# A change to a kernel

A Trainium2 kernel in raw Bass. Each change is traced through the code before it is run; then its result is given, and at the end why.

## The inputs

From the reference program:

~~~python
D_MODEL = 1024
BATCH = 1
SEQ = 256
DEPTH = 2
ATTN_HEADS = 8
HEAD_DIM = 64
ATTN_WIDTH = ATTN_HEADS * HEAD_DIM
LRU_BLOCKS = 8
LRU_BLOCK_W = 64
LRU_WIDTH = LRU_BLOCKS * LRU_BLOCK_W
MIX_WIDTH = ATTN_WIDTH + LRU_WIDTH
IN_COLS = 3 * ATTN_WIDTH + 2 * LRU_WIDTH
DILATED_PAIRS = ((128, 1), (512, 4), (2048, 16))
Q_BLOCK = 128
ROT_DIM = HEAD_DIM // 4
ROPE_THETA = 500000.0
ATTN_SCALE = 1.0 / math.sqrt(HEAD_DIM)
NEG_INF = -1e30
CONV_W = 4
LRU_C = 8.0
D_FF = 3584
N_EXPERTS = 8
TOP_K = 2
N_DENSE = (DEPTH + 1) // 2
N_MOE = DEPTH // 2
RMS_EPS = 1e-6
kernel_name = "hymba_dilated_rglru_moe_trunk"
_drawn_inputs = setup_inputs
def setup_inputs(seed: int = 0) -> dict:
    key = jax.random.key(seed)
    ks = jax.random.split(key, 26)
    f32 = jnp.float32
    def nrm(k, shape, fan_in):
        return jax.random.normal(k, shape, f32) * (fan_in ** -0.5)
    def gain(k, shape):
        return 1.0 + 0.02 * jax.random.normal(k, shape, f32)
    x = jax.random.normal(ks[0], (BATCH, SEQ, D_MODEL), f32)
    offset = jax.random.randint(ks[1], (BATCH, 1), 0, 4096, dtype=jnp.int32)
    positions = (offset + jnp.arange(SEQ, dtype=jnp.int32)[None, :]).astype(jnp.int32)
    u = jax.random.uniform(ks[2], (DEPTH, LRU_WIDTH), f32, 0.9, 0.999)
    a0 = u ** (1.0 / LRU_C)
    lru_lambda = jnp.log(a0) - jnp.log1p(-a0)
    return {
        "x": x,
        "positions": positions,
        "pre_mix_g": gain(ks[3], (DEPTH, D_MODEL)),
        "w_in": nrm(ks[4], (DEPTH, D_MODEL, IN_COLS), D_MODEL),
        "conv_w": nrm(ks[5], (DEPTH, CONV_W, LRU_WIDTH), CONV_W),
        "conv_b": 0.02 * jax.random.normal(ks[6], (DEPTH, LRU_WIDTH), f32),
        "w_rgate": nrm(ks[7], (DEPTH, LRU_BLOCKS, LRU_BLOCK_W, LRU_BLOCK_W), LRU_BLOCK_W),
        "b_rgate": 0.02 * jax.random.normal(ks[8], (DEPTH, LRU_WIDTH), f32),
        "w_igate": nrm(ks[9], (DEPTH, LRU_BLOCKS, LRU_BLOCK_W, LRU_BLOCK_W), LRU_BLOCK_W),
        "b_igate": 0.02 * jax.random.normal(ks[10], (DEPTH, LRU_WIDTH), f32),
        "lru_lambda": lru_lambda,
        "attn_out_g": gain(ks[11], (DEPTH, ATTN_WIDTH)),
        "lru_out_g": gain(ks[12], (DEPTH, LRU_WIDTH)),
        "w_out": nrm(ks[13], (DEPTH, MIX_WIDTH, D_MODEL), MIX_WIDTH),
        "post_mix_g": gain(ks[14], (DEPTH, D_MODEL)),
        "pre_ffn_g": gain(ks[15], (DEPTH, D_MODEL)),
        "post_ffn_g": gain(ks[16], (DEPTH, D_MODEL)),
        "dense_w_gate": nrm(ks[17], (N_DENSE, D_MODEL, D_FF), D_MODEL),
        "dense_w_up": nrm(ks[18], (N_DENSE, D_MODEL, D_FF), D_MODEL),
        "dense_w_down": nrm(ks[19], (N_DENSE, D_FF, D_MODEL), D_FF),
        "router_w": nrm(ks[20], (N_MOE, D_MODEL, N_EXPERTS), D_MODEL),
        "moe_w_gate": nrm(ks[21], (N_MOE, N_EXPERTS, D_MODEL, D_FF), D_MODEL),
        "moe_w_up": nrm(ks[22], (N_MOE, N_EXPERTS, D_MODEL, D_FF), D_MODEL),
        "moe_w_down": nrm(ks[23], (N_MOE, N_EXPERTS, D_FF, D_MODEL), D_FF),
    }
def setup_inputs(seed=0):
    import zlib
    import numpy as np
    out = dict(_drawn_inputs(seed))
    spreads = {}
    factors = {'b_rgate': 8.0, 'b_igate': 8.0}
    for name, (base, spread) in spreads.items():
        noise = np.random.default_rng([zlib.crc32(name.encode()), seed]).standard_normal(out[name].shape)
        drawn = base * np.exp(spread * noise) if base else spread * noise
        out[name] = __import__('jax').numpy.asarray(drawn.astype(out[name].dtype))
    for name, factor in factors.items():
        out[name] = (out[name] * factor).astype(out[name].dtype)
    return out
~~~

## The kernel

This version passes the check below. Parts that the changes do not touch are left out, as marked.

~~~python
from contextlib import ExitStack
import math
import numpy as np
import concourse.bass as bass
from concourse import mybir
F32 = mybir.dt.float32
F32R = mybir.dt.float32r
I32 = mybir.dt.int32
ALU = mybir.AluOpType
ACT = mybir.ActivationFunctionType
AX_X = mybir.AxisListType.X
P = 128
T = 256
TT = T // P
D = 1024
DK = D // P
LAYERS = 2
HEADS, DH = 8, 64
# ... lines 19 to 29 left out
UCOLS = 2048
HCOLS = UCOLS // 2
RING = 7
AHEAD = 7
FC = UCOLS // DK
NCH = FF // FC
FPC = FC // P
EC = 512
ENC = FF // EC
ETC = EC // P
C = 128
# ... lines 41 to 52 left out
def expert_units():
    def two(kind, c):
# ... lines 55 to 62 left out
PRE = []
# ... lines 64 to 70 left out
PRE_AT = {u: n for n, u in enumerate(PRE)}
# ... lines 72 to 108 left out
PRE_MIX, ATTN, POST_MIX, PRE_FFN, POST_FFN = range(5)
# ... lines 110 to 121 left out
def build(nc, x, positions, consts, params, gains, attn_gains, gate_blocks, in_units, out_units,
          dense_gate, dense_up, dense_down, moe_gate, moe_up, moe_down, out):
    with ExitStack() as ctx:
        def sb(name, shape, dt=F32):
            return ctx.enter_context(nc.sbuf_tensor(name, shape, dt))
        def sem(name):
            return ctx.enter_context(nc.semaphore(name))
# ... lines 129 to 202 left out
        silu = flat(lru_a).rearrange("p (a c) -> p a c", a=2)
        prod = flat(lru_b).rearrange("p (a c) -> p a c", a=2)
# ... lines 205 to 208 left out
        gate_sum = flat(lru_d)[:, 0:FPC * T].rearrange("p (f t) -> p f t", f=FPC)
        rows_in = hn[:, 0, :]
        hT_hi, hT_lo = hT_both[:, :, 0, :], hT_both[:, :, 1, :]
# ... lines 212 to 214 left out
        psum = ctx.enter_context(nc.psum_tensor("psum", [P, 8, 512], F32))
        ps = [psum[:, i, :] for i in range(8)]
# ... lines 217 to 238 left out
        lo_ready = sem("lo_ready")
        half_done = sem("half_done")
# ... lines 241 to 245 left out
        hT_hi_ready = sem("hT_hi_ready")
        hT_ready = sem("hT_ready")
# ... lines 248 to 287 left out
        mixA_hi = sem("mixA_hi")
# ... lines 289 to 293 left out
        gate_copied = sem("gate_copied")
        up_copied = sem("up_copied")
        gate_summed = sem("gate_summed")
# ... lines 297 to 326 left out
        tok_hi_ready = sem("tok_hi_ready")
        tok_ready = sem("tok_ready")
# ... lines 329 to 341 left out
        def _(sync):
# ... lines 343 to 364 left out
            def item_loads(item, expert, final=False):
                for n, (kind, c, i) in enumerate(EXPERT_UNITS):
                    sync.wait_ge(lo_ready, item * (2 * NEU) + 2 * (NPRE + n - RING + 1))
                    sync.dma_start(ring[:, (NPRE + n) % RING, :],
                                   source_e[kind][expert, 2 * c + i]).then_inc(unit_loaded[(NPRE + n) % RING], 16)
                    if (kind, c, i) == ("gate", 4, 0) and not final:
                        sync.wait_ge(scattered, 16 * 2 * TT)
                        sync.wait_ge(gathered, item * 2 + 2)
                        sync.dma_start(rows_in, x_items[item + 1]).then_inc(rows_loaded, 16)
# ... lines 374 to 388 left out
        def _(pool):
            pool.wait_ge(std_ready, stat(0, PRE_FFN, TT - 1) + 1)
            pool.memset(flat(lru_g), 0.0).then_inc(rows_zero, 1)
            pool.wait_ge(std_ready, stat(1, PRE_FFN, TT - 1) + 1)
# ... lines 393 to 406 left out
            pool.wait_ge(gain_loaded, 16 * 2 * LAYERS)
# ... lines 408 to 410 left out
            pool.tensor_tensor(hn[:, 1, 512:D], qk[:, 1, 512:D], gain[:, 1, 512:D], ALU.mult).then_inc(y_gained, 1)
        @block.tensor
        def _(pe):
            def product(dst, stationary, moving, start, stop):
                s_hi, s_lo = stationary
                m_hi, m_lo = moving
# ... lines 417 to 422 stand in the diff
                              start=True, stop=True)
            def half_at(h):
                return w_hi[:, h % AHEAD, :], w_lo[:, h % AHEAD, :]
            def cols(w, lo, n, width):
                return lambda k: tuple(v[:, k * width + lo:k * width + lo + n] for v in w)
            def hT(k, a=0, b=T):
                return hT_hi[:, k, a:b], hT_lo[:, k, a:b]
            def turn_rows_of(n, tt):
                for half in range(2):
                    pe.wait_ge(hn_ready, 2 * (TT * n + tt) + half + 1)
                    for k in range(4):
                        kk = 4 * half + k
                        mm = pe.transpose(ps[2 * tt + half][:, k * P:(k + 1) * P],
                                          hn[:, tt, kk * P:(kk + 1) * P], ident)
                    mm.then_inc(norm_tr, 1)
            def norm_head(n):
                if n == 0:
                    pe.wait_ge(cleared, 2)
                    warm(5, 6)
                    pe.wait_ge(ident_loaded, 16)
# ... lines 443 to 448 stand in the diff
                for s in range(2):
                    pe.wait_ge(lo_ready, 2 * n + s + 1)
                    for j in range(2):
                        w = cols(half_at(2 * n + s), j * P, P, FC)
                        for k in range(4):
                            mm = product(ps[bank + j][:, 0:T], w(k), hT(4 * s + k),
                                         start=(s == 0 and k == 0), stop=(s == 1 and k == 3))
                    mm.then_inc(half_done, 1)
# ... lines 457 to 465 left out
            def channels_in_parts(n, bank):
                for s in range(2):
                    pe.wait_ge(lo_ready, 2 * n + s + 1)
                    for j in range(2):
                        w = cols(half_at(2 * n + s), j * P, P, FC)
                        high_weights(bank + j, w, s)
                        mm = low_weights(bank + j, w, s)
                    mm.then_inc(half_done, 1)
            def tokens(n, bank, i, s, tiles=range(TT)):
                if 0 in tiles:
                    pe.wait_ge(lo_ready, 2 * n + s + 1)
                w = cols(half_at(2 * n + s), 0, EC, EC)
                for tt in tiles:
                    for k in range(2):
                        kk = 4 * i + 2 * s + k
                        mm = product(ps[bank + tt], hT(kk, tt * P, (tt + 1) * P), w(k),
# ... lines 482 to 487 stand in the diff
                if layer == 0:
                    warm(2, 4)
# ... lines 490 to 510 stand in the diff
                pe.wait_ge(qk_evac, 2 * layer + 1)
                channels(first + 5, 6)
                pe.wait_ge(u_evac, 2 * (layer + 1))
                for h in range(2):
# ... lines 515 to 533 left out
                def values(n, at, s, tt):
                    if tt == 0:
                        pe.wait_ge(lo_ready, 2 * n + s + 1)
# ... lines 537 to 540 left out
                    if tt == TT - 1:
                        mm.then_inc(half_done, 1)
# ... lines 543 to 554 left out
                def scores(h):
# ... lines 556 to 560 left out
                    for i in range(2):
                        rows, half, t = slice(i * DH, (i + 1) * DH), h // 4, h // 2
# ... lines 563 to 591 left out
                def project(n, s, k, tt, halves=range(2)):
                    if tt == 0 and 0 in halves:
                        pe.wait_ge(lo_ready, 2 * n + s + 1)
                    for half in halves:
                        w = cols(half_at(2 * n + s), half * 512, 512, D)(0)
                        mm = product(ps[2 + 2 * tt + half], hT(k, tt * P, (tt + 1) * P), w,
                                     start=(k == LJ), stop=(k == LJ - 1))
                    if tt == TT - 1 and 1 in halves:
                        mm.then_inc(half_done, 1)
                    return mm
# ... lines 602 to 629 left out
                def turn_out(tt):
                    pe.wait_ge(on_ready, TT * layer + tt + 1)
                    for k in range(LJ):
                        mm = pe.transpose(ps[tt][:, k * P:(k + 1) * P], o_at[:, tt, k * P:(k + 1) * P], ident)
                    mm.then_inc(o_tr, 1)
# ... lines 635 to 643 stand in the diff
                        if tt == 0 or half == 0:
                            mm.then_inc(part_done, 1)
            def last_two(n):
                def piece(back, s, tt, halves=range(2)):
                    c, h = NCH - 1 - back, 2 * (n - back) + s
                    if tt == 0 and 0 in halves:
                        pe.wait_ge(act_ready, c + 1)
                        pe.wait_ge(lo_ready, h + 1)
                    f = FPC * (c % 2) + s
                    a = (act_hi[:, f, tt * P:(tt + 1) * P], act_lo[:, f, tt * P:(tt + 1) * P])
                    for half in halves:
                        w = cols(half_at(h), half * 512, 512, D)(0)
                        mm = product(ps[2 + 2 * tt + half], a, w, start=False, stop=(back == 0 and s == 1))
                    return mm
                piece(1, 0, 0)
                piece(1, 1, 0)
                piece(1, 0, 1).then_inc(half_done, 1)
                for half in range(2):
                    piece(0, 0, 0, (half,))
                    piece(0, 1, 0, (half,)).then_inc(part_done, 1)
                piece(1, 1, 1).then_inc(half_done, 1)
                piece(0, 0, 1, (0,))
                piece(0, 1, 1, (0,)).then_inc(part_done, 1)
                piece(0, 0, 1, (1,)).then_inc(half_done, 1)
                piece(0, 1, 1, (1,)).then_inc(half_done, 1)
            def first_chunk():
# ... lines 670 to 690 stand in the diff
                    for tt in range(TT):
                        at = f * T + tt * P
                        mm = pe.transpose(ps[2][:, at:at + P], prod[:, 0, tt * FC + f * P:tt * FC + (f + 1) * P], ident)
                mm.then_inc(prod0_tr, 1)
            def dense():
                first_chunk()
                for n, (kind, c) in enumerate(DENSE_UNITS):
                    if c == 0 and kind != "down":
                        continue
                    n += PRE_AT[("gate", 0, 0)]
                    bank = 6 if kind == "up" else 0
                    if kind == "gate" and c == 1:
                        pe.wait_ge(silu_ready, 1)
                    if kind == "gate" and c >= 2:
                        pe.wait_ge(gate_summed, c - 1)
                    if kind == "up" and c == 1:
                        turn_first_chunk()
                    if kind == "up":
                        pe.wait_ge(prod_ready, c)
# ... lines 710 to 716 left out
                    for s in range(2):
                        pe.wait_ge(lo_ready, 2 * n + s + 1)
# ... lines 719 to 731 left out
                        mm.then_inc(half_done, 1)
# ... lines 733 to 735 left out
            def logits_of(tt):
                t = slice(tt * P, (tt + 1) * P)
                for k in range(DK):
                    if k % 4 == 0:
                        norm_wait(1, PRE_FFN, k // 4, tt)
# ... lines 741 to 779 left out
            def turn_rows(b, bank):
                for k in range(4):
                    mm = pe.transpose(ps[bank][:, k * C:(k + 1) * C], rows_in[:, (4 * b + k) * P:(4 * b + k + 1) * P],
# ... lines 783 to 786 left out
            def expert_item(item, final):
                def turn_prod(c):
                    pe.wait_ge(prod_ready, item * ENC + (NCH + c + 1))
                    for f in range(ETC):
                        mm = pe.transpose(ps[6][:, f * C:(f + 1) * C], prod[:, c % 2, f * P:(f + 1) * P], ident)
# ... lines 792 to 798 stand in the diff
                        pe.wait_ge(pick_g_ready, 1)
                        for tt in range(TT):
                            mm = pe.transpose(ps[7][:, tt * P:(tt + 1) * P], pick_g[:, tt, :], ident)
                        mm.then_inc(pick_tr, 1)
                    if (kind, c, i) == ("down", ENC - 2, 1):
                        if not final:
                            pe.wait_ge(rows_loaded, item * 16 + 16)
# ... lines 806 to 808 left out
                    if kind == "down" and i == 0:
                        pe.wait_ge(act_ready, item * ENC + (NCH + c + 1))
                    if final and (kind, c, i) == ("down", ENC - 1, 1):
                        h = 2 * (NPRE + n)
                        pe.wait_ge(lo_ready, item * (2 * NEU) + (h + 2))
                        for half in range(2):
                            for s in range(2):
                                f, at = 2 + s, slice((c % 2) * P, (c % 2 + 1) * P)
                                mm = product(ps[4 + half], (act_hi[:, f, at], act_lo[:, f, at]),
                                             cols(half_at(h + s), half * 512, 512, D)(0), start=False, stop=(s == 1))
                            if half == 0:
                                mm.then_inc(down0_done, 1)
                        mm.then_inc(half_done, 2)
                        continue
                    for s in range(2):
                        h = 2 * (NPRE + n) + s
                        pe.wait_ge(lo_ready, item * (2 * NEU) + (h + 1))
                        if kind == "down":
                            f = 2 * i + s
                            a = (act_hi[:, f, (c % 2) * P:(c % 2 + 1) * P], act_lo[:, f, (c % 2) * P:(c % 2 + 1) * P])
                            for half in range(2):
# ... lines 830 to 835 stand in the diff
                                kk = 4 * i + 2 * s + k
                                mm = product(ps[2 * (c % 2) + (kind == "up")], hT(kk, 0, C), w(k),
                                             start=(kk == 0), stop=(kk == DK - 1))
                        mm.then_inc(half_done, 1)
            with pe.Fori(0, extras + (EXPERTS - 1)) as item:
                expert_item(item, False)
# ... lines 842 to 851 left out
        def _(act):
# ... lines 853 to 872 left out
            def split_hi(h, item=None):
# ... lines 874 to 881 left out
                if h >= AHEAD:
                    act.wait_ge(half_done, done)
                act.activation(w_hi[:, h % AHEAD, :], ring[:, n % RING, (h % 2) * HCOLS:(h % 2 + 1) * HCOLS],
                               ACT.Copy).then_inc(hi_ready, 1)
            def keep_up(units, halves=AHEAD):
                while split_next[0] < 2 * units + halves:
                    split_hi(split_next[0])
                    split_next[0] += 1
            def square(q, rows, total):
                if q >= 1:
                    act.wait_ge(sumsq_ready, q)
                act.activation(junk[:, 0:rows.free_size()], rows, ACT.Square, accum_out=total).then_inc(sumsq_ready, 1)
# ... lines 894 to 904 left out
            def sumsq_high(r, rows):
                square(SQUARE_AT[STATS[r], 1], rows, ssq[:, r:r + 1])
                act.wait_ge(floor_ready, floors_made[0])
                act.activation(std[:, r:r + 1], ssq[:, r:r + 1], ACT.Sqrt, scale=1.0 / D,
                               bias=floor_low[:, r:r + 1]).then_inc(std_ready, 1)
            def load_sqrt():
                act.activation(table[:, :], eps[:, :], ACT.Sqrt)
            def sumsq_x(n, tt):
                if n == 0:
                    act.wait_ge(x_loaded[tt], 16)
# ... lines 915 to 922 stand in the diff
                                   ACT.Copy).then_inc(hT_hi_ready, 1)
            def norm_site(n, layer, which, tile1_halves):
                floors = [epsR[:, layer, tt:tt + 1] if which == POST_MIX else None for tt in range(TT)]
                load_sqrt()
                act.wait_ge(part_done, 3 * n - 2)
                if which == POST_MIX:
                    act.wait_ge(epsR_ready, layer + 1)
                sumsq_low(stat(layer, which, 0), ps[2], floors[0])
                act.wait_ge(part_done, 3 * n - 1)
                sumsq_high(stat(layer, which, 0), ps[3])
                keep_up(PRE_AT["in", layer, 0] + 12 if which == POST_MIX else PRE_AT["in", 1, 0] - 2, AHEAD + 1)
# ... lines 934 to 942 stand in the diff
                    act.activation(logitsT[0:EXPERTS, 0:P], ps[4][0:EXPERTS, 0:P], ACT.Copy).then_inc(logitsT_copied, 1)
                norm_hi(n, 1)
            def small_functions():
                act.wait_ge(params_loaded, 16)
                a, b = PAR["router_w"]
                act.activation(rw_hi[:, :, :], par[:, a:b].rearrange("p (k e) -> p k e", k=DK),
                               ACT.Copy).then_inc(rw_hi_ready, 1)
# ... lines 950 to 955 left out
            def mixer(layer):
# ... lines 957 to 969 left out
                for i in range(2):
                    act.wait_ge(half_done, 2 * (first + i + 3))
                    act.activation(u_pad[:, 2 * i:2 * i + 2, TAPS - 1:], psum[:, 2 * i:2 * i + 2, T:2 * T],
                                   ACT.Copy).then_inc(u_part, 1)
# ... lines 974 to 976 left out
                act.wait_ge(half_done, 2 * (first + 5))
                act.activation(lru_g[:, 0:2, :], psum[:, 4:6, T:2 * T], ACT.Copy).then_inc(g_part, 1)
# ... lines 979 to 981 left out
                act.wait_ge(half_done, 2 * (first + 6))
                act.activation(lru_g[:, 2:4, :], psum[:, 6:8, 0:T], ACT.Gelu_apprx_tanh).then_inc(gelu_ready, 1)
# ... lines 984 to 1002 left out
                def heads_hi(half, bank):
                    act.wait_ge(qk_tr, 2 * layer + half + 1)
                    for hi, b in ((q_hi, bank), (k_hi, bank + 1)):
                        act.activation(hi[:, 2 * half:2 * half + 2, :], ps[b].rearrange("p (a t) -> p a t", a=2),
                                       ACT.Copy).then_inc(qkT_hi_ready, 1)
                def values_out(half):
                    act.wait_ge(half_done, 2 * (first + 9 + half))
                    d = slice(half * FC, (half + 1) * FC)
                    act.activation(v_at[:, :, d], psum[:, 2:4, d], ACT.Copy).then_inc(v_evac, 1)
# ... lines 1012 to 1044 left out
                for tt in range(TT):
                    act.wait_ge(o_tr, 2 * layer + tt + 1)
                    act.activation(hT_hi[:, 0:LJ, tt * P:(tt + 1) * P], ps[tt].rearrange("p (k c) -> p k c", k=LJ),
                                   ACT.Copy).then_inc(mixA_hi, 1)
# ... lines 1049 to 1059 left out
            n0 = PRE_AT[("gate", 0, 0)]
            for n, (kind, c) in enumerate(DENSE_UNITS):
                if (kind, c) == ("gate", 2):
                    act.wait_ge(rows_zero, 1)
                    act.dma_start(x_rows.rearrange("(m c) d -> c m d", c=C),
                                  flat(lru_g).unsqueeze(1).to_broadcast([P, NITEM + 1, D])).then_inc(y_stored, 16)
                    act.dma_start(y_rows[(EXPERTS - 1) * C:, :].rearrange("(m c) d -> c m d", c=C),
                                  flat(lru_g).unsqueeze(1).to_broadcast([P, NEXTRA + 1, D])).then_inc(y_stored, 16)
                if (kind, c) == ("gate", 0):
                    act.wait_ge(half_done, 2 * (n0 + 1))
                    act.activation(silu[:, 0, :].rearrange("p (t f) -> p t f", t=TT), psum[:, 0:2, 0:FC],
                                   ACT.Silu).then_inc(silu_ready, 1)
                if kind == "gate" and c >= 1:
                    act.wait_ge(half_done, 2 * (n0 + n + 1))
                    act.wait_ge(silu_ready, c)
                    act.activation(gate_sum, psum[:, 0:2, T:2 * T], ACT.Copy).then_inc(gate_copied, 1)
                if (kind, c) == ("gate", 1):
                    act.wait_ge(prod0_tr, 1)
                    act.activation(act_hi[:, 0:FPC, :], ps[2].rearrange("p (f t) -> p f t", f=FPC),
                                   ACT.Copy).then_inc(act_hi_ready, 1)
                if kind == "up" and c >= 1:
                    act.wait_ge(half_done, 2 * (n0 + n + 1))
                    act.activation(prod[:, c % 2, :].rearrange("p (f t) -> p f t", f=FPC), psum[:, 6:8, T:2 * T],
                                   ACT.Copy).then_inc(up_copied, 1)
                if (kind, c) != ("up", NCH - 1) and n + 2 < len(DENSE_UNITS):
                    keep_up(n0 + n + 1)
                if kind == "gate" and c >= 1:
                    act.wait_ge(gate_summed, c)
                    act.activation(silu[:, c % 2, :].rearrange("p (f t) -> p f t", f=FPC), gate_sum,
                                   ACT.Silu).then_inc(silu_ready, 1)
                if kind == "up" and c >= 1:
                    act.wait_ge(prod_ready, c + 1)
                    act.activation(act_hi[:, FPC * (c % 2):FPC * (c % 2 + 1), :],
                                   prod[:, c % 2, :].rearrange("p (f t) -> p f t", f=FPC),
                                   ACT.Copy).then_inc(act_hi_ready, 1)
                if (kind, c) == ("up", NCH - 1):
                    keep_up(n0 + n + 1)
# ... lines 1097 to 1100 left out
            def tok_hi(first):
                for b, bank in enumerate((7, 3)):
                    act.wait_ge(gathered, first + (b + 1))
                    act.activation(hT_hi[:, 4 * b:4 * b + 4, 0:C], ps[bank].rearrange("p (k c) -> p k c", k=4),
                                   ACT.Copy).then_inc(tok_hi_ready, 1)
# ... lines 1106 to 1108 left out
            def expert_item(item, final):
                def turned_hi(c):
                    act.wait_ge(prod_tr, item * ENC + (c + 1))
                    act.activation(act_hi[:, :, (c % 2) * P:(c % 2 + 1) * P], ps[6].rearrange("p (f c) -> p f c", f=ETC),
                                   ACT.Copy).then_inc(act_hi_ready, 1)
                for n, (kind, c, i) in enumerate(EXPERT_UNITS):
                    if kind == "up" and i == 1:
                        act.wait_ge(half_done, item * (2 * NEU) + 2 * (NPRE + n + 1))
                        act.activation(silu[:, c % 2, :], ps[2 * (c % 2)], ACT.Silu).then_inc(silu_ready, 1)
# ... lines 1118 to 1121 left out
                    if final and (kind, c, i) == ("gate", 1, 0):
                        act.wait_ge(y_stored, item * 16 + 32)
                        act.activation(ssq[:, 0:1], eps[:, :], ACT.Copy).then_inc(y_all, 1)
                    if final and (kind, c, i) == ("down", 0, 1):
                        act.wait_ge(pick_tr, 1)
                        act.activation(pick_gT, ps[7][:, 0:T], ACT.Copy).then_inc(pick_gT_ready, 1)
                    if not final and (kind, c, i) == ("down", ENC - 1, 0):
                        tok_hi(item * 2 + 2)
                    if (kind, c, i) == ("down", ENC - 1, 1):
                        if final:
                            act.wait_ge(down0_done, 1)
                            act.activation(ye[:, 0:512], ps[4], ACT.Copy).then_inc(ye0_ready, 1)
                        else:
                            act.wait_ge(half_done, item * (2 * NEU) + 2 * (NPRE + NEU))
                            act.wait_ge(y_stored, item * 16 + 32)
                            act.activation(ye, psum[:, 4:6, :].rearrange("p a b -> p (a b)"),
                                           ACT.Copy).then_inc(ye_ready, 1)
                            act.wait_ge(ye_ready, item + 1)
                            act.dma_start(y_items[item], ye).then_inc(y_stored, 16)
# ... lines 1141 to 1154 left out
        def _(dve):
            links = [0]
            def link(ins):
                links[0] += 1
                ins.then_inc(dve_chain, 1)
                dve.wait_ge(dve_chain, links[0])
# ... lines 1161 to 1167 left out
            def keep_up(units, halves=AHEAD):
                while split_next[0] < 2 * units + halves:
                    split_lo(split_next[0])
                    split_next[0] += 1
# ... lines 1172 to 1240 left out
            def norm_lo(n, tt, halves=range(2)):
                for half in halves:
                    dve.wait_ge(hT_hi_ready, 4 * n + 2 * tt + half + 1)
                    minus(hT_lo[:, 4 * half:4 * half + 4, tt * P:(tt + 1) * P],
                          ps[2 * tt + half].rearrange("p (k c) -> p k c", k=4),
                          hT_hi[:, 4 * half:4 * half + 4, tt * P:(tt + 1) * P]).then_inc(hT_ready, 1)
            def weighted(layer, which, tt, half):
                if tt == 0 and half == 0:
                    dve.wait_ge(gain_loaded, 16 * (2 * layer + (which == POST_FFN) + 1))
                dve.wait_ge(sumsq_ready, SQUARE_AT[(layer, which, tt), half] + 1)
                d = slice(half * 512, (half + 1) * 512)
                link(dve.tensor_tensor(hn[:, tt, d], ps[2 + 2 * tt + half], gain[:, 1, d], ALU.mult))
            def update(layer, which, tt):
                r = stat(layer, which, tt)
                factor(r)
                dve.scalar_tensor_tensor(out=xs[:, tt, :], in0=hn[:, tt, :], scalar=rstd[:, r:r + 1],
                                         in1=xs[:, tt, :], op0=ALU.mult, op1=ALU.add).then_inc(x_updated, 1)
            def weighted_ahead(n):
                dve.wait_ge(part_done, 3 * n)
                dve.tensor_tensor(hn[:, 1, 0:512], ps[4], gain[:, 1, 0:512], ALU.mult).then_inc(weighted_low, 1)
                dve.wait_ge(weighted_low, n)
            def norm_site(n, layer, which):
# ... lines 1263 to 1277 stand in the diff
                if n == 2 * LAYERS - 1:
                    choose(0)
                norm_lo(n, 1)
            def choose(tt):
# ... lines 1282 to 1285 left out
                dve.scalar_tensor_tensor(out=code, in0=logits, scalar=second, in1=cc("first"),
                                         op0=ALU.is_ge, op1=ALU.mult)
# ... lines 1288 to 1299 left out
            def rotate(layer, half, tt):
# ... lines 1301 to 1312 left out
                dve.tensor_tensor(t2, rot[:, 2, :, :], rot[:, 3, :, :], ALU.add).then_inc(rot_ready, 1)
            def mixer(layer):
# ... lines 1315 to 1328 left out
                def heads_in(half):
                    dve.wait_ge(half_done, 2 * (first + 2 + 6 * half))
                    dve.tensor_copy(qk[:, :, half * AW:(half + 1) * AW], psum[:, 6:8, :]).then_inc(qk_evac, 1)
# ... lines 1332 to 1406 left out
                for h in range(HEADS + 1):
# ... lines 1408 to 1412 left out
                    if h == 1:
                        dve.wait_ge(half_done, 2 * (first + 9) + 1)
# ... lines 1415 to 1449 left out
                for tt in range(TT):
                    dve.wait_ge(mixA_hi, 2 * layer + tt + 1)
                    minus(hT_lo[:, 0:LJ, tt * P:(tt + 1) * P], ps[tt].rearrange("p (k c) -> p k c", k=LJ),
                          hT_hi[:, 0:LJ, tt * P:(tt + 1) * P]).then_inc(mixA_ready, 1)
                keep_up(first + 11)
                keep_up(first + 12)
                norm_site(2 * layer + 1, layer, POST_MIX)
                if layer + 1 < LAYERS:
                    keep_up(first + 13)
                    keep_up(first + 14)
            mixer(0)
            n0 = PRE_AT[("gate", 0, 0)]
            for n, (kind, c) in enumerate(DENSE_UNITS):
                if (kind, c) == ("up", 0):
                    dve.wait_ge(half_done, 2 * (n0 + 2))
                    dve.wait_ge(silu_ready, 1)
                    dve.tensor_tensor(prod[:, 0, :].rearrange("p (t f) -> p t f", t=TT),
                                      silu[:, 0, :].rearrange("p (t f) -> p t f", t=TT), psum[:, 6:8, 0:FC],
                                      ALU.mult).then_inc(prod_ready, 1)
                if kind == "gate" and c >= 1:
                    dve.wait_ge(gate_copied, c)
                    dve.tensor_tensor(gate_sum, gate_sum, psum[:, 0:2, 0:T], ALU.add).then_inc(gate_summed, 1)
                if (kind, c) == ("gate", 1):
                    dve.wait_ge(act_hi_ready, 1)
                    minus(act_lo[:, 0:FPC, :], ps[2].rearrange("p (f t) -> p f t", f=FPC),
                          act_hi[:, 0:FPC, :]).then_inc(act_ready, 1)
                if kind == "up" and c >= 1:
                    two = [v[:, c % 2, :].rearrange("p (f t) -> p f t", f=FPC) for v in (prod, silu)]
                    dve.wait_ge(up_copied, c)
                    link(dve.tensor_tensor(two[0], two[0], psum[:, 6:8, 0:T], ALU.add))
                    dve.wait_ge(silu_ready, c + 1)
                    dve.tensor_tensor(two[0], two[0], two[1], ALU.mult).then_inc(prod_ready, 1)
                if (kind, c) != ("up", NCH - 1) and n + 2 < len(DENSE_UNITS):
                    keep_up(n0 + n + 1)
                if kind == "up" and c >= 1:
                    f = slice(FPC * (c % 2), FPC * (c % 2 + 1))
                    dve.wait_ge(act_hi_ready, c + 1)
                    minus(act_lo[:, f, :], two[0], act_hi[:, f, :]).then_inc(act_ready, 1)
                if (kind, c) == ("up", NCH - 1):
                    keep_up(n0 + n + 1)
# ... lines 1490 to 1501 left out
            def tok_lo(first):
                for b, bank in enumerate((7, 3)):
                    dve.wait_ge(tok_hi_ready, first + (b + 1))
                    minus(hT_lo[:, 4 * b:4 * b + 4, 0:C], ps[bank].rearrange("p (k c) -> p k c", k=4),
                          hT_hi[:, 4 * b:4 * b + 4, 0:C]).then_inc(tok_ready, 1)
# ... lines 1507 to 1591 left out
            for o, bank in enumerate(COMB_BANKS):
                tt, half = o // 2, o % 2
                dst = qk[:, tt, half * 512:(half + 1) * 512]
# ... lines 1595 to 1605 left out
def kernel(**inputs):
# ... lines 1607 to 1616 left out
    def columns_in_units(w):
        n, _, cols = w.shape
        return keep(w.reshape(n, DK, P, cols // FC, FC).transpose(0, 3, 2, 1, 4).reshape(n, cols // FC, P, UCOLS))
    def rows_in_units(w):
        n, rows, _ = w.shape
        return keep(w.reshape(n, rows // 256, 2, P, D).transpose(0, 1, 3, 2, 4).reshape(n, rows // 256, P, UCOLS))
    def columns_in_half_units(w):
        n, _, cols = w.shape
# ... lines 1625 to 1627 left out
    halves = np.concatenate([q_cols[0], k_cols[0], q_cols[1], k_cols[1]])
# ... lines 1629 to 1656 left out
~~~

## The check

Each version is built for the chip and then run in the instruction-level simulator with its race detector on. The run must end, and the outputs must be finite and agree with the reference within bounds. A version can fail by a data race, a semaphore race, a deadlock, NaN or inf, wrong values, a read of memory that it has not written, or a refusal by the build. The simulator fills memory that was never written with NaN and refuses most reads of bytes that still belong to an earlier tile. The race detector takes semaphore waits and drains, with what follows from them, as order. Queue order serves between TensorE's matmuls and transposes, except in the row-tile case below; on another engine it does not order a compute instruction's write after an earlier compute instruction's read, whatever the distance. It also counts as data races, when nothing orders them, two engines on one PSUM bank and 32-partition quadrant, reads included; two matmuls from different row tiles of one tiling mode into one bank and quadrant; and two Pool instructions in which different Q7 cores both read or both write the same 16 partitions, the cores being counted from each operand's start partition. A wait on an engine's compute instruction covers its earlier compute instructions. Most reads of SBUF or PSUM bytes last written under another tensor's name are refused, padding included.

## Change 1, to the kernel above

~~~diff
--- before.py
+++ after.py
@@ -417,6 +417,10 @@
                 pe.matmul(dst, s_hi, m_hi, start=start, stop=False)
                 pe.matmul(dst, s_hi, m_lo, start=False, stop=False)
                 return pe.matmul(dst, s_lo, m_hi, start=False, stop=stop)
+            def high_passes(dst, high, moving, start):
+                m_hi, m_lo = moving
+                pe.matmul(dst, high, m_hi, start=start, stop=False)
+                pe.matmul(dst, high, m_lo, start=False, stop=False)
             def warm(n, bank):
                 for _ in range(n):
                     pe.matmul(ps[bank], ones[:, :], ones[:, :].unsqueeze(1).to_broadcast([P, 4, P]),
@@ -443,6 +447,8 @@
                 elif n == 2 * LAYERS - 1:
                     warm(1, 6)
                 turn_rows_of(n, 0)
+            def norm_hi_wait(n, half, tt):
+                pe.wait_ge(hT_hi_ready, 4 * n + 2 * tt + half + 1)
             def norm_wait(layer, which, half, tt=TT - 1):
                 pe.wait_ge(hT_ready, 4 * (2 * layer + (which == PRE_FFN)) + 2 * tt + half + 1)
             def channels(n, bank):
@@ -482,6 +488,21 @@
                                      start=(kk == 0), stop=(kk == DK - 1))
                 if TT - 1 in tiles:
                     mm.then_inc(half_done, 1)
+            def token_highs(n, bank, i, s, tt):
+                if tt == 0:
+                    pe.wait_ge(lo_ready, 2 * n + s + 1)
+                w = cols(half_at(2 * n + s), 0, EC, EC)
+                for k in range(2):
+                    kk = 4 * i + 2 * s + k
+                    high_passes(ps[bank + tt], hT_hi[:, kk, tt * P:(tt + 1) * P], w(k), start=(kk == 0))
+            def token_lows(n, bank, i, s, tt):
+                w = cols(half_at(2 * n + s), 0, EC, EC)
+                for k in range(2):
+                    kk = 4 * i + 2 * s + k
+                    mm = pe.matmul(ps[bank + tt], hT_lo[:, kk, tt * P:(tt + 1) * P], w(k)[0],
+                                   start=False, stop=(kk == DK - 1))
+                if tt == TT - 1:
+                    mm.then_inc(half_done, 1)
             def mixer(layer):
                 first = PRE_AT[("in", layer, 0)]
                 norm_head(2 * layer)
@@ -490,21 +511,35 @@
                     turn_rows_of(0, 1)
                     warm(2, 4)
                     for i in range(2):
-                        norm_wait(0, PRE_MIX, i, 1)
                         for s in range(2):
-                            tokens(first + i, 6, i, s)
+                            for tt in range(TT):
+                                norm_hi_wait(0, i, tt)
+                                token_highs(first + i, 6, i, s, tt)
+                            norm_wait(0, PRE_MIX, i, 1)
+                            for tt in range(TT):
+                                token_lows(first + i, 6, i, s, tt)
                 else:
                     warm(1, 7)
+                    norm_hi_wait(2 * layer, 0, 0)
+                    token_highs(first, 6, 0, 0, 0)
+                    norm_wait(layer, PRE_MIX, 0, 0)
+                    token_lows(first, 6, 0, 0, 0)
+                    token_highs(first, 6, 0, 1, 0)
+                    token_lows(first, 6, 0, 1, 0)
+                    norm_hi_wait(2 * layer, 1, 0)
+                    token_highs(first + 1, 6, 1, 0, 0)
+                    token_highs(first + 1, 6, 1, 1, 0)
+                    turn_rows_of(2 * layer, 1)
+                    norm_wait(layer, PRE_MIX, 1, 0)
+                    token_lows(first + 1, 6, 1, 0, 0)
+                    token_lows(first + 1, 6, 1, 1, 0)
                     for i in range(2):
-                        norm_wait(layer, PRE_MIX, i, 0)
-                        for s in range(2):
-                            if i == 1 and s == 1:
-                                turn_rows_of(2 * layer, 1)
-                            tokens(first + i, 6, i, s, (0,))
-                    for i in range(2):
+                        norm_hi_wait(2 * layer, i, 1)
+                        token_highs(first + i, 6, i, 0, 1)
                         norm_wait(layer, PRE_MIX, i, 1)
-                        for s in range(2):
-                            tokens(first + i, 6, i, s, (1,))
+                        token_lows(first + i, 6, i, 0, 1)
+                        token_highs(first + i, 6, i, 1, 1)
+                        token_lows(first + i, 6, i, 1, 1)
                 channels_in_parts(first + 2, 0)
                 channels_in_parts(first + 3, 2)
                 channels_in_parts(first + 4, 4)
@@ -635,9 +670,21 @@
                 turn_out(0)
                 turn_out(1)
                 for tt in range(TT):
+                    pe.wait_ge(mixA_hi, 2 * layer + tt + 1)
+                    rows = slice(tt * P, (tt + 1) * P)
+                    for k in range(2):
+                        if tt == 0:
+                            pe.wait_ge(lo_ready, 2 * (first + 12) + k + 1)
+                        for half in range(2):
+                            w = cols(half_at(2 * (first + 12) + k), half * 512, 512, D)(0)
+                            high_passes(ps[2 + 2 * tt + half], hT_hi[:, k, rows], w, start=False)
                     pe.wait_ge(mixA_ready, 2 * layer + tt + 1)
                     for k in range(2):
-                        project(first + 12, k, k, tt)
+                        for half in range(2):
+                            w = cols(half_at(2 * (first + 12) + k), half * 512, 512, D)(0)
+                            mm = pe.matmul(ps[2 + 2 * tt + half], hT_lo[:, k, rows], w[0], start=False, stop=False)
+                        if tt == TT - 1:
+                            mm.then_inc(half_done, 1)
                     for half in range(2):
                         for k in range(2, LJ):
                             mm = project(first + 13, k % 2, k, tt, (half,))
@@ -670,21 +717,41 @@
                 n0 = PRE_AT[("gate", 0, 0)]
                 norm_head(1)
                 warm(1, 7)
-                for tt in range(TT):
-                    for h in range(4):
-                        if h < 2:
-                            norm_wait(0, PRE_FFN, h, tt)
-                        if tt == 0:
-                            if h == 3:
-                                turn_rows_of(1, 1)
-                            pe.wait_ge(lo_ready, 2 * n0 + h + 1)
-                        s, bank = h % 2, (0 if h < 2 else 6)
-                        w = cols(half_at(2 * n0 + h), 0, FC, FC)
-                        for k in range(4):
-                            mm = product(ps[bank + tt][:, 0:FC], hT(4 * s + k, tt * P, (tt + 1) * P), w(k),
-                                         start=(s == 0 and k == 0), stop=(s == 1 and k == 3))
-                        if tt == TT - 1:
-                            mm.then_inc(half_done, 1)
+                def piece(h, tt):
+                    return ps[(0 if h < 2 else 6) + tt][:, 0:FC], cols(half_at(2 * n0 + h), 0, FC, FC), h % 2
+                def highs(h, tt):
+                    if tt == 0:
+                        pe.wait_ge(lo_ready, 2 * n0 + h + 1)
+                    dst, w, s = piece(h, tt)
+                    for k in range(4):
+                        high_passes(dst, hT_hi[:, 4 * s + k, tt * P:(tt + 1) * P], w(k), start=(s == 0 and k == 0))
+                def lows(h, tt):
+                    dst, w, s = piece(h, tt)
+                    for k in range(4):
+                        mm = pe.matmul(dst, hT_lo[:, 4 * s + k, tt * P:(tt + 1) * P], w(k)[0],
+                                       start=False, stop=(s == 1 and k == 3))
+                    if tt == TT - 1:
+                        mm.then_inc(half_done, 1)
+                norm_hi_wait(1, 0, 0)
+                highs(0, 0)
+                norm_wait(0, PRE_FFN, 0, 0)
+                lows(0, 0)
+                norm_hi_wait(1, 1, 0)
+                highs(1, 0)
+                highs(2, 0)
+                lows(2, 0)
+                highs(3, 0)
+                turn_rows_of(1, 1)
+                norm_wait(0, PRE_FFN, 1, 0)
+                lows(1, 0)
+                lows(3, 0)
+                for h in range(4):
+                    if h < 2:
+                        norm_hi_wait(1, h, 1)
+                    highs(h, 1)
+                    if h < 2:
+                        norm_wait(0, PRE_FFN, h, 1)
+                    lows(h, 1)
             def turn_first_chunk():
                 pe.wait_ge(prod_ready, 1)
                 for f in range(FPC):
@@ -792,7 +859,7 @@
                     mm.then_inc(prod_tr, 1)
                 for n, (kind, c, i) in enumerate(EXPERT_UNITS):
                     if (kind, c) == ("gate", 0):
-                        pe.wait_ge(tok_ready, item * 2 + (i + 1))
+                        pe.wait_ge(tok_hi_ready, item * 2 + (i + 1))
                     if (kind, c, i) == ("up", c, 0) and c >= 1:
                         turn_prod(c - 1)
                     if final and (kind, c, i) == ("down", 0, 1):
@@ -830,6 +897,16 @@
                                 w = cols(half_at(h), half * 512, 512, D)(0)
                                 mm = product(ps[4 + half], a, w, start=(c == 0 and f == 0),
                                              stop=(c == ENC - 1 and f == ETC - 1))
+                        elif (kind, c) == ("gate", 0):
+                            w = cols(half_at(h), 0, EC, EC)
+                            for k in range(2):
+                                kk = 4 * i + 2 * s + k
+                                high_passes(ps[0], hT_hi[:, kk, 0:C], w(k), start=(kk == 0))
+                            if s == 0:
+                                pe.wait_ge(tok_ready, item * 2 + (i + 1))
+                            for k in range(2):
+                                kk = 4 * i + 2 * s + k
+                                mm = pe.matmul(ps[0], hT_lo[:, kk, 0:C], w(k)[0], start=False, stop=(kk == DK - 1))
                         else:
                             w = cols(half_at(h), 0, EC, EC)
                             for k in range(2):
@@ -915,8 +992,8 @@
                 else:
                     act.wait_ge(x_updated, TT * (n - 1) + tt + 1)
                 sumsq(stat(n // 2, PRE_FFN if n % 2 else PRE_MIX, tt), xs[:, tt, :])
-            def norm_hi(n, tt):
-                for half in range(2):
+            def norm_hi(n, tt, halves=range(2)):
+                for half in halves:
                     act.wait_ge(norm_tr, 4 * n + 2 * tt + half + 1)
                     act.activation(hT_hi[:, 4 * half:4 * half + 4, tt * P:(tt + 1) * P],
                                    ps[2 * tt + half].rearrange("p (k c) -> p k c", k=4),
@@ -934,9 +1011,11 @@
                 sumsq_x(n, 0)
                 act.wait_ge(weighted_low, n)
                 sumsq_low(stat(layer, which, 1), ps[4], floors[1])
+                if n < 2 * LAYERS - 1:
+                    norm_hi(n, 0, (0,))
                 act.wait_ge(half_done, tile1_halves)
                 sumsq_high(stat(layer, which, 1), ps[5])
-                norm_hi(n, 0)
+                norm_hi(n, 0, (1,) if n < 2 * LAYERS - 1 else (0, 1))
                 sumsq_x(n, 1)
                 if n == 2 * LAYERS - 1:
                     act.wait_ge(logitsT_ready, 1)
@@ -1263,15 +1342,17 @@
                 weighted(layer, which, 0, 0)
                 weighted(layer, which, 0, 1)
                 update(layer, which, 0)
+                if n < 2 * LAYERS - 1:
+                    keep_up(PRE_AT["in", layer, 0] + 12 if which == POST_MIX else PRE_AT["in", 1, 0] - 2, AHEAD + 1)
                 weighted_ahead(n)
                 normalise(n, 0)
-                weighted(layer, which, 1, 1)
                 if n < 2 * LAYERS - 1:
                     norm_lo(n, 0, (0,))
+                    weighted(layer, which, 1, 1)
                     update(layer, which, 1)
                     norm_lo(n, 0, (1,))
-                    keep_up(PRE_AT["in", layer, 0] + 12 if which == POST_MIX else PRE_AT["in", 1, 0] - 2, AHEAD + 1)
                 else:
+                    weighted(layer, which, 1, 1)
                     update(layer, which, 1)
                     norm_lo(n, 0)
                 normalise(n, 1)
~~~

### Trace

1. The diff, in order.
 - `high_passes` is a new helper. It issues the two matmuls with a high stationary operand and leaves out the third.
 - `norm_hi_wait` is a new wait on `hT_hi_ready`, which ACT increments.
 - `token_highs` and `token_lows` split `tokens` into passes. They touch `ps[bank+tt]`, `hT_hi`, `hT_lo`, `lo_ready` and `half_done`.
 - `mixer` input tokens are reordered in banks 6 and 7. Layer 1 also moves `turn_rows_of(2 * layer, 1)`, which writes banks 2 and 3.
 - Output projection: unit `first + 12` is split into highs after `mixA_hi` and lows after `mixA_ready`, in banks 2 to 5.
 - `first_chunk` is split into `highs` and `lows` in banks 0, 1, 6 and 7.
 - Expert item: the wait at gate 0 becomes `tok_hi_ready`, and the lows wait for `tok_ready`. The bank is 0.
 - ACT `norm_hi` takes `halves`. Half 0 of tile 0 now comes before the `half_done` wait.
 - DVE `norm_site`: `keep_up` moves earlier, and `weighted(...,1,1)` comes after `norm_lo(n, 0, (0,))`.

2. `high_passes` computes s_hi*m_hi and s_hi*m_lo; the added matmul supplies s_lo*m_hi through `w(k)[0]`. The three terms equal those of `product`. The callers pass the high view alone as stationary and the pair `w(k)` as moving, so shapes match. `token_highs` starts at kk == 0 only (i=0, s=0, k=0), and `token_lows` stops at kk == 7. Each sum is complete.

3. Mixer tokens, layer 0. For i=0, s=0, tt=0 the wait is `hT_hi_ready >= 1`, then bank 6 is written; bank 7 is written at tt=1, after its own wait. Tile 0 lows follow `norm_wait(0, PRE_MIX, i, 1)`, that is `hT_ready >= 3` for i=0 and 4 for i=1. Value 3 follows 1 and 2 because DVE runs `norm_lo` for tile 0 first. Banks 6 and 7 are not the banks 0 to 3 that `norm_lo` reads. Nothing overlaps.

4. Mixer tokens, layer 1. Tile 0 uses bank 6 and tile 1 uses bank 7. `turn_rows_of(2, 1)` waits for `hn_ready` 7 and 8, then writes banks 2 and 3. Lows for unit first+1 wait for `hT_ready` 10, which concerns tile 0 and does not depend on tile 1's transposes. `half_done` is incremented at tt == 1 in the order (0,0), (0,1), (1,0), (1,1), the order of halves. The counts hold.

5. Output projection. The highs write `ps[2 + 2*tt + half]`, banks 2 to 5. DVE's `minus` into `hT_lo` reads `ps[tt]`, banks 0 and 1. The banks differ, `start=False` continues sums started at `k == LJ`, and `half_done` gets one increment each for k=0 and k=1 at tt=1. This closes.

6. Expert gate 0. Highs write `ps[0]`; `tok_lo` reads banks 7 and 3. The lows of s=0 wait for `tok_ready >= item*2 + i + 1`, and s=1 comes later on the same queue. Bank 0 is disjoint from the banks being subtracted, so the early start meets no reader there.

7. Moved `keep_up` on DVE at n=1. Its limit is 2*(first+12)+8 = 2*first+32 halves. The last half, 2*first+31, reuses the slot of 2*first+24, whose `half_done` comes from PE's tile 1 pass of unit first+12. PE reaches that pass with no need of this `keep_up`: its own weights, up to half 2*first+27, fall under the preceding `keep_up(first + 12)`, whose limit is 2*first+31. At n=2 the limit is 2*PRE_AT["in",1,0]+4; the last half needs the first half of the second-last unit, released by `piece(1, 0, 1)`, and PE gets there similarly. No cycle shows. `split_lo` itself is left out.

8. ACT's `norm_hi(n, 0, (0,))` waits for `norm_tr >= 4n+1`. PE gives it from `turn_rows_of(n, 0)` after its remaining projection, and DVE gives `hn_ready` through `normalise(n, 0)`, which no longer stands behind `weighted(...,1,1)`. The `sumsq_high` wait lies after it on ACT, while DVE's half 1 weighting waits for that square but now comes after `norm_lo(n, 0, (0,))`. The chain runs forward.

9. `first_chunk`, where n=1. `norm_head(1)` ends in `turn_rows_of(1, 0)`, which transposes half 0 into `ps[0]` and half 1 into `ps[1]`. ACT copies `ps[0]` into `hT_hi[:, 0:4, 0:128]` and raises `hT_hi_ready` to 5. DVE's `norm_lo(1, 0, (0,))` then executes
 `dve.wait_ge(hT_hi_ready, ...)` with value 5, and `minus(...)` whose second operand is `ps[2 * tt + half]`, that is `ps[0]`, all 512 columns. It raises `hT_ready` to 5 when done.

10. On PE, the new lines are `norm_hi_wait(1, 0, 0)`, value 5 of `hT_hi_ready`, and `highs(0, 0)`. `piece(0, 0)` gives `ps[0 + 0][:, 0:FC]`, bank 0, columns 0 to 255, with `start=True` at k=0. So PE overwrites the transposed rows on the very event that lets DVE begin reading them. Is there another order? The removed code had `norm_wait(0, PRE_FFN, 0, 0)`, `hT_ready >= 5`, before the first product; now that wait stands after `highs(0, 0)`.

11. Could `pe.wait_ge(lo_ready, 2 * n0 + h + 1)` cover it? Output units run to first+13, so n0 appears to be first+14 (the `PRE` table is left out). Half 2*n0 = 2*first+28 is below the 2*first+31 of `keep_up(first + 12)`, before `norm_site`, and also below the moved `keep_up`, before `norm_lo`. The increment therefore precedes the read and orders nothing after it. `warm(1, 7)` touches bank 7 only. The access stays unordered: DVE reads bank 0 while TensorE writes it, all quadrants. The Trainium skill's PSUM page makes such an overlap a collision even at different columns, and here the bytes overlap as well, so `hT_lo` may take product values.

12. The other pieces of the chunk: `highs(1, 0)` also writes bank 0, after the `hT_ready` 5 wait. Bank 6 has no norm reader. Tile 1's `highs(0, 1)` writes bank 1, whose DVE reader signals `hT_ready` 6, already awaited by `norm_wait(0, PRE_FFN, 1, 0)`. Only bank 0 is exposed.

13. Weighing: the token, projection and expert sites keep their new early matmuls out of banks still being subtracted. `first_chunk` does not. Wrong values could follow, but the missing order between the DVE read and the PE write exists on every schedule, so the race detector is expected to report it first.

Verdict before the run: it fails with a data race (chance of passing: 3 in 100).

### Result

The version failed with a data race.

~~~text
PsumBankConflict: PSUM bank conflict (core 0): PE WRITE(psum) and the earlier DVE READ(psum) both use PSUM bank 0, partitions 0-31, and nothing orders them: the earlier instruction is DVE instruction #203 and engine PE is only synchronized with DVE instructions through #202.
Prior Instruction I-7692 : DVE TensorTensor wait:S[hT_hi_ready]>=5 out=[dt.float32r@hT_both_set+256:[[4096, 128], [512, 4], [1, 128]]] in=[dt.float32@psum_set:[[4096, 128], [1, 512]], dt.float32@hT_both_set:[[4096, 128], [512, 4], [1, 128]]] op=AluOpType.subtract  update:S[hT_ready]++1
Current Instruction I-1644 :  PE Matmult wait:S[lo_ready]>=29 out=[dt.float32@psum_set:[[4096, 128], [1, 256]]] in=[dt.float32r@w_hi_set:[[7168, 128], [1, 256]], dt.float32r@hT_both_set:[[4096, 128], [1, 128]]] start_tensor_calc=True stop_tensor_calc=False tile_size=(128, 128) tile_position=(0, 0) 
~~~

## Trying a fix

Steps 9 to 11 found this fault. DVE #203 is the `minus` of `norm_lo(1, 0, (0,))`, which waits for `hT_hi_ready` 5 and reads bank 0; the PE matmul of `highs(0, 0)`, with `lo_ready` 29, writes bank 0 before `norm_wait` for `hT_ready` 5.

~~~diff
--- before.py
+++ after.py
@@ -734,11 +734,11 @@
                         mm.then_inc(half_done, 1)
                 norm_hi_wait(1, 0, 0)
+                highs(2, 0)
+                norm_wait(0, PRE_FFN, 0, 0)
+                lows(2, 0)
                 highs(0, 0)
-                norm_wait(0, PRE_FFN, 0, 0)
                 lows(0, 0)
                 norm_hi_wait(1, 1, 0)
                 highs(1, 0)
-                highs(2, 0)
-                lows(2, 0)
                 highs(3, 0)
                 turn_rows_of(1, 1)
~~~

The early matmuls now go to bank 6, which no norm subtraction reads, and bank 0 is first written after `hT_ready` 5. Each bank still starts with `s == 0`, and the `half_done` increments at tile 1 keep their order. The earlier wait for `lo_ready` 31 likely needs only halves that `keep_up(first + 12)` supplies. What remains is a second fault hidden by the first, in the moved DVE work or in left-out lines. Chance of passing: 85 in 100.

The patched version passed the check.

The run confirms that waiting for `hT_ready` 5 before bank 0 is written, with the early matmuls moved to bank 6, closes the fault; nothing was run on a chip. The patch cures it. It gives up the overlap of `highs(0, 0)` with the subtraction of half 0, while `highs(2, 0)` takes that place. No other printed place needs mending. The run tested the change's other hunks only together. That `lo_ready` 31 is reached in time rests in part on the left-out `split_lo` and `PRE` table; the run ended, so the wait was met.

## Why change 1 failed

The kernel before had `norm_wait(0, PRE_FFN, h, tt)` ahead of the product, which proved the read finished. The rule that decides, two engines on one bank and quadrant unordered, is in the check. The Trainium skill's PSUM page says such overlap raises `PSUM_COLLISION` and corrupts reads, so the result on a chip can be wrong too (not run); here `start=True` also overwrites the bytes being read.

The trace in hindsight. Steps 9 to 11 decided it. The message's `lo_ready` count, 2 * n0 + 0 + 1 = 29, gives n0 = 14 and settles the doubt over the left-out `PRE` table. Step 4 is false: "waits for `hn_ready` 7 and 8"; 2 * (TT * n + tt) + half + 1 with n = 2 and tt = 1 gives 11 and 12. That does not change its bank argument. Step 8 is false where it says that `normalise(n, 0)` "no longer stands behind `weighted(...,1,1)`": it stood before that call in the old code too, and what moved ahead of the call is `norm_lo(n, 0, (0,))`. Step 3's order "because DVE runs `norm_lo` for tile 0 first" rests on left-out lines for n = 0, and step 7 leaves `split_lo` unseen. The patched version, which retains both sites, ran clean.

To carry over. When a matmul is moved from a wait on the low half to a wait on the high half, check whether it writes a bank and quadrant that the low-half subtraction still reads with nothing else ordering the two, since the high-half event also starts that read.
